# A change to a kernel

A Trainium2 kernel in Tile. Each change is traced through the code before it is run; then its result is given, and at the end why.

## The inputs

From the reference program:

~~~python
D_MODEL = 1024
BATCH = 1
SEQ = 1024
DEPTH = 1
H_R = 8
N_R = 64
C_R = H_R * N_R
DECAY_LORA = 64
AAA_LORA = 64
GATE_LORA = 128
RW_SIZES = (C_R, C_R, C_R, DECAY_LORA, AAA_LORA, GATE_LORA)
RW_COLS = sum(RW_SIZES)
LNX_EPS = 64e-5
H_M = 4
DK_M = 64
DV_M = 128
C_MQK = H_M * DK_M
C_MV = H_M * DV_M
ML_SIZES = (C_MQK, C_MQK, C_MV, C_MV, H_M, H_M)
ML_COLS = sum(ML_SIZES)
QK_CONV = 4
CHUNK = 64
GATE_CAP = 15.0
N_IN = RW_COLS + ML_COLS
D_MIX = C_R + C_MV
D_FF = 2816
FFN_CONV = 3
NORM_EPS = 1e-6
_first_inputs = first_inputs
_narrow_inputs = first_inputs
DEPTH_2 = 2
HEAD_DIM = 64
A_HEADS = 4
B_HEADS = 6
C_Q_HEADS = 6
C_KV_HEADS = 2
C_GROUP = C_Q_HEADS // C_KV_HEADS
A_W = A_HEADS * HEAD_DIM
B_W = B_HEADS * HEAD_DIM
C_W = C_Q_HEADS * HEAD_DIM
C_KV_W = C_KV_HEADS * HEAD_DIM
Q_BLOCK = 128
BAND_BLOCK = 128
SWA_WINDOW = 128
DILATED_PATTERNS = ((128, 1), (512, 4), (2048, 16))
ROPE_THETA = 10000.0
RMS_EPS = 1e-6
IN_COLS = sum(SPLIT_SIZES)
def setup_inputs(seed=0):
    out = dict(first_inputs(seed))
    for name, value in second_inputs(seed + 1).items():
        if name != "x":
            out[name + "_2"] = value
    return out
def setup_inputs(seed=0):
    import zlib
    import numpy as np
    out = dict(_drawn_inputs(seed))
    spreads = {}
    factors = {'norm_g_2': 6.837, 'b_forget_2': 4.22, 'sinks_2': 8.0}
    for name, (base, spread) in spreads.items():
        noise = np.random.default_rng([zlib.crc32(name.encode()), seed]).standard_normal(out[name].shape)
        drawn = base * np.exp(spread * noise) if base else spread * noise
        out[name] = __import__('jax').numpy.asarray(drawn.astype(out[name].dtype))
    for name, factor in factors.items():
        out[name] = (out[name] * factor).astype(out[name].dtype)
    return out
~~~

## The kernel

This version passes the check below. Parts that the changes do not touch are left out, as marked.

~~~python
import math
from contextlib import ExitStack, contextmanager
import numpy as np
import concourse.bacc as bacc
import concourse.bass as bass
import concourse.tile as tile
from concourse import mybir
from concourse.bass_utils import run_bass_kernel_spmd
F32 = mybir.dt.float32
F32R = mybir.dt.float32r
F16 = mybir.dt.float16
BF16 = mybir.dt.bfloat16
I32 = mybir.dt.int32
AF = mybir.ActivationFunctionType
ALU = mybir.AluOpType
AX = mybir.AxisListType
PSUM = bass.MemoryType.PSUM
DRAM = bass.MemoryType.DRAM
T = 1024
D = 1024
NF = 22
NEG = -1.0e30
NW1 = 27
NW2 = 53
_PC = {}
# ... lines 26 to 32 left out
NP = _n
_CC = {}
# ... lines 35 to 40 left out
NC = _n
def constants():
    c = np.zeros((128, NC), np.float32)
    def put(name, a):
        o, w = _CC[name]
        c[:a.shape[0], o:o + w] = a
# ... lines 47 to 85 left out
class Kern:
    def __init__(self, tc, ap, stop=None, dbg=None):
        self.tc, self.nc, self.ap = tc, tc.nc, ap
        self.n = 0
        self.stop, self.dbg = stop, dbg or {}
    def t(self, pool, shape, tag, dt=F32, **kw):
        self.n += 1
        return pool.tile(shape, dt, tag=tag, name=f"{tag}_{self.n}", **kw)
    @contextmanager
    def pools(self, side=None, **kw):
        with ExitStack() as st:
            out = []
            for name, bufs in kw.items():
                self.n += 1
                if name.startswith("ps"):
                    out.append(st.enter_context(self.tc.tile_pool(name=f"{name}{self.n}", bufs=bufs, space=PSUM, side=side)))
                else:
                    out.append(st.enter_context(self.tc.tile_pool(name=f"{name}{self.n}", bufs=bufs, side=side)))
            yield out if len(out) > 1 else out[0]
    def par(self, name, j=0, n=1):
        o, _ = _PC[name]
        return self.pk[:, o + j:o + j + n]
    def cload(self, pool, name, parts=128):
        o, w = _CC[name]
        t = self.t(pool, [parts, w], "c_" + name)
        self.nc.sync.dma_start(t, self.ap["cst"][:parts, o:o + w])
        return t
    def act(self, out, in_, func=AF.Copy, bias=None, scale=1.0, **kw):
        if bias is None:
            self.nc.scalar.activation(out, in_, func, scale=scale, **kw)
        else:
            self.nc.scalar.activation(out, in_, func, bias=bias, scale=scale, **kw)
    def tt(self, out, a, b, op=ALU.mult, eng=None):
        (eng or self.nc.vector).tensor_tensor(out, a, b, op=op)
    def ts(self, out, a, s1, s2=None, op0=ALU.mult, op1=ALU.add, eng=None):
        if s2 is None:
            (eng or self.nc.vector).tensor_scalar(out, a, s1, None, op0=op0)
        else:
            (eng or self.nc.vector).tensor_scalar(out, a, s1, s2, op0=op0, op1=op1)
    def stt(self, out, a, s, b, op0=ALU.mult, op1=ALU.add, **kw):
        self.nc.vector.scalar_tensor_tensor(out, a, s, b, op0=op0, op1=op1, **kw)
    def mm(self, out, lhsT, rhs, start=True, stop=True):
        self.nc.tensor.matmul(out, lhsT, rhs, start=start, stop=stop)
    def tr(self, out, in_, ident):
        self.nc.tensor.transpose(out, in_, ident)
    def rsqrt(self, pool, v, tag):
        sh = list(v.shape)
        y = self.t(pool, sh, tag + "y")
        q = self.t(pool, sh, tag + "q")
        self.ts(y.bitcast(I32), v.bitcast(I32), 1, op0=ALU.logical_shift_right)
        self.ts(y.bitcast(I32), y.bitcast(I32), -1.0, 1597463007.0)
        for _ in range(4):
            self.tt(q, y, y)
            self.stt(q, q, -0.5, v, op0=ALU.mult, op1=ALU.mult)
            self.stt(y, q, 1.5, y, op0=ALU.add, op1=ALU.mult)
        return y
    def wsplit(self, src, n=1024, lo=None):
        raw = self.t(self.wp, [128, 1024], "wraw")
        self.nc.sync.dma_start(raw[:, :n], src)
        hi = self.t(self.wp, [128, 1024], "whi", F32R)
        lw = self.t(self.wp, [128, 1024], "wlo", F32R)
        for o in range(0, n, 512):
            w = min(512, n - o)
            self.act(hi[:, o:o + w], raw[:, o:o + w])
            self.tt(lw[:, o:o + w], raw[:, o:o + w], hi[:, o:o + w], ALU.subtract, eng=lo)
        return hi, lw
    def mm3(self, acc, w, wsl, x, xsl, first, last):
        wh, wl = w[0][wsl], w[1][wsl]
        xh, xl = x[0][xsl], x[1][xsl]
        self.mm(acc, wh, xh, start=first, stop=False)
        self.mm(acc, wh, xl, start=False, stop=False)
        self.mm(acc, wl, xh, start=False, stop=last)
    def proj(self, ps, src, acts, evac, kt=8, tag="acc", lo=None):
        w = self.wsplit(src, kt * 128, lo=lo)
        for hf in range(2):
            acc = self.t(ps, [128, 512], tag)
            for k in range(kt):
                self.mm3(acc, w, np.s_[:, k * 128:(k + 1) * 128], acts[hf], np.s_[:, k, :],
                         k == 0, k == kt - 1)
            evac(hf, acc)
    def new_act(self, pool):
        return (self.t(pool, [128, 8, 512], "act", F32R), self.t(pool, [128, 8, 512], "act", F32R))
    def split(self, hi, lo, src, scale=None, lo_eng=None):
        if scale is None:
            self.act(hi, src)
            self.tt(lo, src, hi, ALU.subtract, eng=lo_eng)
        else:
            self.act(hi, src, scale=scale)
            self.stt(lo, src, scale, hi, op0=ALU.mult, op1=ALU.subtract)
    def run(self):
        tc, nc, ap = self.tc, self.nc, self.ap
        with self.pools(cst=1) as cp:
            self.cp = cp
            self.pk = self.t(cp, [128, NP], "pk")
            nc.sync.dma_start(self.pk, ap["par"])
            self.ident = self.cload(cp, "ident")
            self.ones = self.t(cp, [128, 4], "ones")
            nc.vector.memset(self.ones, 1.0)
            self.identb = self.t(cp, [128, 128], "identb", BF16)
            nc.vector.tensor_copy(self.identb, self.ident)
            self.dp = tc.tile_pool(name="dram", bufs=1, space=DRAM)
            with self.dp as self.dp:
                self.whole()
    def dram(self, shape, tag):
        self.n += 1
        return self.dp.tile(shape, F32, name=f"{tag}_{self.n}", tag=f"{tag}_{self.n}")
    def whole(self):
        with self.pools(wp=2, psp=3) as (self.wp, self.pp):
            yd = [[self.dram([128, 4, 512], "yd") for _ in range(2)] for _ in range(2)]
            self.block1(yd)
    def block1(self, yd):
        nc, ap = self.nc, self.ap
        gR, gK, gV, gL = (self.dram([128, n, T], "pT") for n in (4, 4, 4, 2))
        gQ, gW, gO = (self.dram([128, 4, T], "pT") for _ in range(3))
        gG = self.dram([128, 1, T], "pT")
        where = ([(gR, j) for j in range(4)] + [(gK, j) for j in range(4)] + [(gV, j) for j in range(4)]
                 + [(gL, 0), (gL, 1)] + [(gQ, j) for j in range(4)] + [(gW, j) for j in range(4)]
                 + [(gO, j) for j in range(4)] + [(gG, 0)])
        RW = [12, 13] + list(range(12))
        ML = [26] + list(range(14, 26))
        right = ExitStack()
        with self.pools(stg=2, bcp=1, a1=2) as (stg, bcp, a1):
            BC = self.t(bcp, [128, 2, 512], "BC")
            acts = [None, self.new_act(a1)]
            def unit(j, halves):
                w = self.wsplit(ap["w_in"][j])
                for hf in halves:
                    acc = self.gemm(w, acts[hf])
                    st = self.t(stg, [128, 512], "stage")
                    self.tt(st, acc, BC[:, hf])
                    g, i = where[j]
                    nc.sync.dma_start(g[:, i, hf * 512:hf * 512 + 512], st)
            with self.pools(a0=2) as a0:
                acts[0] = self.new_act(a0)
                with self.pools(x0=4, nrm=2) as (xp, sp):
                    for hf in range(2):
                        self.first_norm(xp, sp, self.pp, hf, acts[hf], BC)
                for j in RW:
                    unit(j, (0,))
                for j in ML:
                    unit(j, (0, 1))
            names = dict(rc=1, rl=2, re=1, ro=1, r2=2, r3=3, rx=1, psm=2, psc=1, pse=1)
            R = dict(zip(names, right.enter_context(self.pools(side="right", **names))))
            rw = self.rwkv(R, gR, gK, gV, gL, yd[0])
            for _ in range(3):
                next(rw)
            self.mlstm(gQ, gW, gO, gG, yd[1])
            for j in RW:
                unit(j, (1,))
        for _ in rw:
            pass
        if self.stop == "mix":
            for i in range(2):
                for hf in range(2):
                    nc.sync.dma_start(
                        self.dbg["yT"].rearrange("(g k p) t -> p g k t", p=128, k=4)[:, i, :, hf * 512:(hf + 1) * 512],
                        yd[i][hf])
            right.close()
            return
        self.rest(yd, right)
    def first_norm(self, xp, sp, ps, hf, acts, BC):
        nc, ap = self.nc, self.ap
        cs = slice(hf * 512, hf * 512 + 512)
        st = self.stats(1)
        g = self.par("norm1", 0, 8)
        for k in range(8):
            x = self.t(xp, [128, 512], "x")
            nc.sync.dma_start(x, ap["xT"][k * 128:(k + 1) * 128, cs])
            self.act(acts[0][:, k], x, scale=g[:, k:k + 1])
            self.stt(acts[1][:, k], x, g[:, k:k + 1], acts[0][:, k], op0=ALU.mult, op1=ALU.subtract)
            self.stat_add(sp, st, x, [None])
        s = self.stat_sum(ps, "p", st)
        v = self.t(sp, [128, 4], "nv")
        self.ts(v, s[:, 0:4], 1.0 / D, 1e-6)
        bc = self.bcast(ps, "p", self.rsqrt(sp, v, "nr"))
        nc.vector.tensor_copy(BC[:, hf], bc)
    def gemm(self, w, act, tag="p"):
        acc = self.t(self.pp, [128, 512], tag)
        for k in range(8):
            self.mm3(acc, w, np.s_[:, k * 128:(k + 1) * 128], act, np.s_[:, k, :], k == 0, k == 7)
        return acc
    def rest(self, yd, right):
        self.psn = None
        ap = self.ap
        xd = [[self.dram([128, 512], "xd") for _ in range(2)] for _ in range(8)]
        F = [None, None]
        with self.pools(acA=2) as self.acA:
            with self.pools(**self.ffn_pools(0)) as P:
                right.close()
                F[0] = self.half1(0, P, self.acA, yd, xd)
                for _ in range(8):
                    next(F[0])
                rs = ExitStack()
                self.acB = rs.enter_context(self.pools(side="right", acB=2))
                with self.pools(side="right", psn=2) as self.psn, self.pools(side="right", **self.ffn_pools(1)) as P1:
                    F[1] = self.half1(1, P1, self.acB, yd, xd)
                    next(F[1])
                    for a0 in F[0]:
                        pass
                    for a1 in F[1]:
                        pass
            acts = [a0, a1]
            self.psn = None
            if self.stop in ("x1", "ffn"):
                rs.close()
                return
            for l in range(2):
                acts, xd = self.layer2(l, acts, xd)
                if self.stop == f"l{l}":
                    break
            rs.close()
    def ffn_pools(self, hf):
        return dict(fx=1, fg=3, fa=1, nrm=1, ol=3, cr=1)
    def half1(self, hf, P, ac, yd, xd):
        nc, ap = self.nc, self.ap
        fx, fg, fa, sp, ol, cr = P
        ps = self.pp
        cs = slice(hf * 512, hf * 512 + 512)
        xs = self.t(fx, [128, 8, 512], "xs")
        y = self.new_act(ac)
        for i in range(2):
            for j in range(4):
                yl = self.t(ol, [128, 512], "xo")
                nc.sync.dma_start(yl, yd[i][hf][:, j])
                self.split(y[0][:, 4 * i + j], y[1][:, 4 * i + j], yl)
        st = self.stats(1)
        self.out_half(ol, sp, self.pp, "p", xs, y, ap["w_out"],
                      lambda c: ap["xT"][c * 128:(c + 1) * 128, cs], st, [None])
        h2 = self.new_act(ac)
        self.norm_fin(sp, self.psn or ps, "n" if self.psn else "p", st, xs, self.par("norm2", 0, 8), h2)
        if self.stop == "x1":
            self.dump(xs, hf)
            yield
            return
        if hf == 0:
            self.carry = self.t(cr, [128, NF, 2], "carry")
        yield
        gf = self.par("normf", 0, 8)
        st = self.stats(2)
        for gi in range(NF // 2):
            G = []
            for f in (2 * gi, 2 * gi + 1):
                a = self.t(fa, [128, 514], "a")
                if hf == 0:
                    nc.vector.memset(a[:, 0:2], 0.0)
                else:
                    nc.vector.tensor_copy(a[:, 0:2], self.carry[:, f])
                acc = self.gemm(self.wsplit(ap["w_up1"][2 * f]), h2)
                self.act(a[:, 2:514], acc)
                if hf == 0:
                    nc.vector.tensor_copy(self.carry[:, f], a[:, 512:514])
                cv = self.t(fa, [128, 512], "cv")
                self.act(cv, a[:, 0:512], AF.Identity, bias=self.par("fb", f), scale=self.par("fw", f))
                for i in (1, 2):
                    self.stt(cv, a[:, i:i + 512], self.par("fw", 22 * i + f), cv)
                self.act(cv, cv, AF.Silu)
                acc = self.gemm(self.wsplit(ap["w_up1"][2 * f + 1]), h2)
                gh = self.t(fg, [128, 512], "gh", F32R)
                gl = self.t(fg, [128, 512], "gl", F32R)
                self.tt(cv, cv, acc)
                self.split(gh, gl, cv)
                G.append((gh, gl))
            for cq in range(2):
                w = self.wsplit(ap["w_dn"][gi * 2 + cq])
                for ci in range(4):
                    acc = self.t(ps, [128, 512], "p")
                    for j in range(2):
                        o = j * 512 + ci * 128
                        self.mm3(acc, w, np.s_[:, o:o + 128], G[j], np.s_[:, :], j == 0, j == 1)
                    c = cq * 4 + ci
                    self.tt(xs[:, c], xs[:, c], acc, ALU.add)
                    if gi == NF // 2 - 1 and self.stop != "ffn":
                        self.stat_add(sp, st, xs[:, c], [None, gf[:, c:c + 1]])
            yield
        if self.stop == "ffn":
            self.dump(xs, hf)
            yield
            return
        gg = self.t(sp, [128, 8], "gg")
        self.tt(gg, gf, self.par("n2", 0, 8))
        s = self.stat_sum(self.psn, "n", st)
        v = self.t(sp, [128, 8], "nv8")
        self.ts(v[:, 0:4], s[:, 0:4], 1.0 / D, 1e-6)
# ... lines 369 to 375 left out
        acts = self.new_act(ac)
        self.scaled(sp, xs, gg, self.bcast(self.psn, "n", rr), acts)
        bc = self.bcast(self.psn, "n", r)
        for c in range(8):
            self.stt(xs[:, c], xs[:, c], gf[:, c:c + 1], bc, op0=ALU.mult, op1=ALU.mult)
            nc.sync.dma_start(xd[c][hf], xs[:, c])
        yield acts
    def dump(self, xs, hf):
        for c in range(8):
            self.nc.sync.dma_start(self.dbg["xT"][c * 128:(c + 1) * 128, hf * 512:hf * 512 + 512], xs[:, c])
    def stats(self, n):
        return [None] * n
    def stat_add(self, sp, st, x, gains):
        for i, g in enumerate(gains):
            sc = 1.0 if g is None else g
            if st[i] is None:
                st[i] = self.t(sp, [128, 512], f"nacc{i}")
                self.act(st[i], x, AF.Square, scale=sc)
            else:
                sq = self.t(sp, [128, 512], "nsq")
                self.act(sq, x, AF.Square, scale=sc)
                self.tt(st[i], st[i], sq, ALU.add)
    def stat_sum(self, ps, tag, st):
        s = self.t(ps, [128, 512], tag)
        for i, acc in enumerate(st):
            for tb in range(4):
                self.mm(s[:, 4 * i + tb:4 * i + tb + 1], acc[:, tb * 128:(tb + 1) * 128], self.ones[:, 0:1])
        return s
    def bcast(self, ps, tag, r):
        bc = self.t(ps, [128, 512], tag)
        for tb in range(4):
            self.mm(bc[:, tb * 128:(tb + 1) * 128], r[:, tb:tb + 1].to_broadcast([128, 128]), self.ident)
        return bc
    def scaled(self, sp, xs, g, bc, acts):
        for k in range(8):
            h = self.t(sp, [128, 512], "nh", bufs=2)
            self.stt(h, xs[:, k], g[:, k:k + 1], bc, op0=ALU.mult, op1=ALU.mult)
            self.split(acts[0][:, k], acts[1][:, k], h)
    def norm_fin(self, sp, ps, tag, st, xs, g, acts):
        s = self.stat_sum(ps, tag, st)
        v = self.t(sp, [128, 4], "nv")
        self.ts(v, s[:, 0:4], 1.0 / D, 1e-6)
        bc = self.bcast(ps, tag, self.rsqrt(sp, v, "nr"))
        self.scaled(sp, xs, g, bc, acts)
    def out_half(self, ol, sp, ps, tag, xs, y, w, xold, st, gains):
        nc = self.nc
        for c in range(8):
            wt = self.wsplit(w[c])
            xo = self.t(ol, [128, 512], "xo")
            nc.sync.dma_start(xo, xold(c))
            acc = self.t(ps, [128, 512], tag)
            for k in range(8):
                self.mm3(acc, wt, np.s_[:, k * 128:(k + 1) * 128], y, np.s_[:, k, :], k == 0, k == 7)
            self.tt(xs[:, c], xo, acc, ALU.add)
            self.stat_add(sp, st, xs[:, c], gains)
    def rwkv(self, R, gR, gK, gV, gL, yd):
        nc, ap = self.nc, self.ap
# ... lines 433 to 460 left out
        S = self.t(R["r2"], [128, 4, 64], "S")
        nc.vector.memset(S, 0.0)
        self.rk = k
        units = {}
        def elementwise(u):
            units[u] = self.rw_elem(R, u, gR, gK, gV, gL)
        def prepare(u):
            units[u].update(self.rw_prep(R, units[u]))
        elementwise(0)
        prepare(0)
        elementwise(1)
        yield
        for u in range(8):
            S, yps = self.rw_chain(R, units[u], S)
            if u + 1 < 8:
                prepare(u + 1)
            self.rw_out(R, units[u], yps, yd, u)
            if u + 2 < 8:
                elementwise(u + 2)
            del units[u]
            yield
    def rw_elem(self, R, u, gR, gK, gV, gL):
        nc = self.nc
        rl, re, r2, r3, pe_ = R["rl"], R["re"], R["r2"], R["r3"], R["pse"]
        kc = self.rk
        gp = nc.gpsimd
        t0 = 128 * u
        def mix(g, n, j0, M, pool=False):
            raw = self.t(rl, [128, 4, 129], "raw")
            if u == 0:
                nc.vector.memset(raw[:, 0:n, 0:1], 0.0)
                nc.sync.dma_start(raw[:, 0:n, 1:129], g[:, :, 0:128])
            else:
                nc.sync.dma_start(raw[:, 0:n], g[:, :, t0 - 1:t0 + 128])
            if pool:
# ... lines 496 to 503 left out
        L = self.t(re, [128, 2, 128], "ML")
        mix(gL, 2, 12, L)
        tw = self.t(re, [64, 128], "tw")
        self.act(tw, L[0:64, 0], AF.Tanh)
        sg = self.t(r3, [128, 128], "sg")
        self.act(sg, L[:, 1], AF.Tanh, scale=0.5)
        self.ts(sg, sg, 0.5, 0.5)
        CUM = self.t(re, [128, 4, 128], "CUM")
        A = self.t(re, [128, 4, 128], "A")
        uw = self.t(pe_, [128, 4, 128], "e")
        for hp in range(4):
            self.mm(uw[:, hp], kc["wup"][0:64, hp * 128:hp * 128 + 128], tw)
        for hp in range(4):
            self.act(CUM[:, hp], uw[:, hp], AF.Tanh, bias=kc["wa0"][:, hp:hp + 1], scale=0.5)
        ua = self.t(pe_, [128, 4, 128], "e")
        for hp in range(4):
            self.mm(ua[:, hp], kc["wup"][64:128, hp * 128:hp * 128 + 128], L[64:128, 0])
        for hp in range(4):
# ... lines 522 to 529 left out
        E1 = self.t(re, [128, 4, 2, 65], "E1")
        nc.vector.memset(E1[:, :, :, 0:1], 1.0)
        self.act(E1[:, :, :, 1:65], ch(CUM), AF.Exp)
        EN = CUM
        self.act(EN, CUM, AF.Exp, scale=-1.0)
        EC = self.t(r3, [128, 2, 4], "EC")
# ... lines 536 to 538 left out
        KA = self.t(re, [128, 4, 128], "KA")
        SQ = self.t(re, [128, 4, 128], "t1")
        for hp in range(4):
# ... lines 542 to 544 left out
        for hp in range(4):
# ... lines 546 to 552 left out
        for hp in range(4):
            self.mm(bc[:, hp], rnb[:, 2 * hp:2 * hp + 2].rearrange("p a b -> p (a b)"), self.ident)
        self.tt(KA, KA, bc)
        AR = self.t(r2, [128, 4, 2, 128], "AR")
        BK = self.t(re, [128, 4, 4, 64], "BK")
# ... lines 558 to 560 left out
        K2 = self.t(re, [128, 4, 128], "t1")
        for hp in range(4):
            self.ts(K2[:, hp], A[:, hp], 1.0, self.par("k_a", hp), op0=ALU.subtract, op1=ALU.mult)
        self.stt(K2, K2, 1.0, Kx, op0=ALU.add, op1=ALU.mult)
        self.tt(BK[:, :, 0:4:3, :], ch(K2), ch(EN), eng=gp)
        Rx = self.t(re, [128, 4, 128], "MK")
        mix(gR, 4, 0, Rx, pool=True)
        self.tt(AR[:, :, :, 64:128], ch(Rx), E1[:, :, :, 1:65], eng=gp)
        V = self.t(re, [128, 4, 128], "V")
        mix(gV, 4, 8, V, pool=True)
        RK = A
        for hp in range(4):
            self.stt(RK[:, hp], Rx[:, hp], self.par("r_k", hp), K2[:, hp], op0=ALU.mult, op1=ALU.mult)
        bp = self.t(pe_, [128, 4, 128], "e")
        self.mm(fl(bp), kc["bones"], fl(RK))
        BON = self.t(r2, [128, 4, 128], "BON")
        self.tt(BON, bp, V)
        return dict(AR=AR, BK=BK, V=V, BON=BON, EC=EC, sg=sg)
    def rw_prep(self, R, U):
        nc = self.nc
        rx, r2, psm = R["rx"], R["r2"], R["psm"]
        kc = self.rk
        gp = nc.gpsimd
        AR, BK, V = U["AR"], U["BK"], U["V"]
        am = kc["am"]
        H = [slice(0, 64), slice(64, 128)]
        fl2 = lambda x: x.rearrange("p a b -> p (a b)")
        AA = self.t(rx, [128, 8, 2, 64], "AA")
        AM = self.t(r2, [128, 8, 2, 64], "AM")
        for hh in range(2):
            for g in range(2):
                apm = self.t(psm, [128, 4, 128], "m")
                for h2 in range(2):
                    for c in range(2):
                        self.mm(apm[:, h2 * 2 + c], fl2(BK[H[hh], 2 * g + h2, 2 * c:2 * c + 2, :]),
                                AR[H[hh], 2 * g + h2, c, :])
                h0 = hh * 4 + 2 * g
                for T_, o in ((AA, 0), (AM, 64)):
                    self.tt(T_[:, h0:h0 + 2].rearrange("p a c t -> p (a c) t"), apm[:, :, o:o + 64],
                            am[:, None, o:o + 64].to_broadcast([128, 4, 64]))
        GA = self.t(rx, [128, 8, 64], "GA", F16)
        GT = self.t(rx, [128, 8, 64], "GT")
        for c in range(2):
            ur = H[1 - c]
            idb = kc["idc"][ur, None, :].to_broadcast([64, 8, 64])
            self.tt(GA[ur], idb, AA[ur, :, c, :], ALU.add)
            self.tt(GT[ur], idb, AA[ur, :, c, :], ALU.subtract, eng=gp)
        def prod(lhs, rhs):
            p = self.t(psm, [128, 8, 64], "m")
            for h in range(8):
                for ur in H:
                    self.mm(p[ur, h], lhs[ur, h], rhs[ur] if len(rhs.shape) == 2 else rhs[ur, h])
            return p
        bc8 = lambda m: m[:, None, :].to_broadcast([128, 8, 64])
        Y = self.t(rx, [128, 8, 64], "Y16", F16)
        self.tt(Y, prod(GA, kc["id16"]), bc8(kc["lvl"][:, 0]))
        X = self.t(rx, [128, 8, 64], "X16", F16)
        self.tt(X, GA, bc8(kc["lvlx"]), eng=gp)
        UV = self.t(r2, [128, 2, 4, 128], "UV")
        pv = self.t(psm, [128, 4, 128], "m")
        for hp in range(4):
            self.tr(pv[:, hp], V[:, hp], self.ident)
        for c in range(2):
            self.act(UV[H[c], c], pv[H[c]])
        BT = self.t(r2, [128, 2, 4, 128], "BT")
        for c in range(2):
            pb = self.t(psm, [128, 4, 128], "m")
            for hp in range(4):
                self.tr(pb[:, hp], fl2(BK[:, hp, 2 * c:2 * c + 2, :]), self.ident)
            self.act(BT[:, c], pb)
        for li in range(1, 6):
            Z = self.t(rx, [128, 8, 64], "Z16", F16)
# ... lines 633 to 635 left out
            if li < 5:
                Y = self.t(rx, [128, 8, 64], "Y16", F16)
                X = self.t(rx, [128, 8, 64], "X16", F16)
            else:
                Y = self.t(rx, [128, 8, 64], "Yf")
                X = self.t(rx, [128, 8, 64], "Xf")
            self.act(Y, py)
            self.act(X, px)
        AV = self.t(r2, [128, 4, 128], "AV")
        pav = self.t(psm, [128, 4, 128], "m")
        for c in range(2):
            for h in range(8):
                hh, hp = h // 4, h % 4
                self.mm(pav[H[1 - c], hp, hh * 64:hh * 64 + 64], AA[H[c], h, c, :], UV[H[c], c, hp, hh * 64:hh * 64 + 64])
        self.act(AV, pav)
        idb = bc8(kc["idc"])
        Xb = self.t(rx, [128, 8, 64], "Xb", BF16)
        gp.tensor_copy(Xb, X)
        E = self.t(rx, [128, 8, 64], "E", BF16)
        self.tt(E, idb, prod(GT, Y), ALU.subtract)
        self.tt(Y, Y, prod(Xb, E), ALU.add)
        self.tt(X, X, prod(E, Xb), ALU.add)
        E = self.t(rx, [128, 8, 64], "E", BF16)
        self.tt(E, idb, prod(GT, Y), ALU.subtract)
        Xb = self.t(rx, [128, 8, 64], "Xb", BF16)
        self.act(Xb, X)
        TT = self.t(r2, [128, 8, 64], "TT")
        self.tt(TT, X, prod(E, Xb), ALU.add)
        return dict(AM=AM, UV=UV, AV=AV, TT=TT, BT=BT)
    def rw_chain(self, R, U, S):
        nc = self.nc
        rx, r2, psc, psu = R["rx"], R["r2"], R["psc"], R["pse"]
        AR, EC, AM, UV, AV, TT, BT = (U[n] for n in ("AR", "EC", "AM", "UV", "AV", "TT", "BT"))
        H = [slice(0, 64), slice(64, 128)]
        P = self.t(psc, [128, 2, 8, 64], "P")
        for c in range(2):
            ur, yr = H[1 - c], H[c]
            for hp in range(4):
                for hh in range(2):
                    self.mm(P[ur, hh, hp], AR[H[hh], hp, c, 0:64], S[H[hh], hp])
            RH = self.t(rx, [128, 4, 2, 64], "RH")
            self.tt(RH[ur].rearrange("p a h t -> p h a t"), P[ur, :, 0:4],
                    AV[ur].rearrange("p a (h t) -> p h a t", t=64), ALU.add)
            pu = self.t(psu, [128, 4, 128], "e")
            for hp in range(4):
                for hh in range(2):
                    self.mm(pu[ur, hp, hh * 64:hh * 64 + 64], TT[ur, hh * 4 + hp], RH[ur, hp, hh])
            self.act(UV[ur, c], pu[ur])
            psn = self.t(psu, [128, 4, 64], "e")
            for hp in range(4):
                for hh in range(2):
                    self.mm(psn[H[hh], hp], BT[:, c, hp, H[hh]], UV[:, c, hp, H[hh]])
            Sn = self.t(r2, [128, 4, 64], "S")
            self.tt(Sn, S, psn, ALU.add)
            self.tt(Sn, Sn, EC[:, c, :, None].to_broadcast([128, 4, 64]))
            for hp in range(4):
                for hh in range(2):
                    self.mm(P[yr, hh, 4 + hp], AR[H[hh], hp, c, 64:128], S[H[hh], hp], True, False)
                    self.mm(P[yr, hh, 4 + hp], AM[:, hh * 4 + hp, c, :], UV[:, c, hp, H[hh]], False, True)
            S = Sn
        YS = self.t(R["ro"], [128, 8, 64], "YS")
        self.act(YS.rearrange("p (a h) t -> p h a t", h=2), P[:, :, 4:8])
        return S, YS
    def rw_out(self, R, U, YS, yd, u):
        nc = self.nc
        ro, pe_ = R["ro"], R["pse"]
        gp = nc.gpsimd
        mu = self.t(ro, [128, 8], "ymu")
        nc.vector.tensor_reduce(mu, YS, axis=AX.X, op=ALU.add)
        self.ts(mu, mu, 1.0 / 64)
        self.tt(YS, YS, mu[:, :, None].to_broadcast([128, 8, 64]), ALU.subtract, eng=gp)
        YQ = self.t(ro, [128, 8, 64], "YQ")
        self.act(YQ, YS, AF.Square)
        va = self.t(ro, [128, 8], "yva")
        nc.vector.tensor_reduce(va, YQ, axis=AX.X, op=ALU.add)
        self.ts(va, va, 1.0 / 64, 64e-5)
        rs = self.rsqrt(ro, va, "yr")
        self.tt(YS, YS, rs[:, :, None].to_broadcast([128, 8, 64]), eng=gp)
        pyt = self.t(pe_, [128, 4, 128], "e")
        for hp in range(4):
            self.tr(pyt[:, hp], YS[:, 2 * hp:2 * hp + 2].rearrange("p a b -> p (a b)"), self.ident)
        YO = self.t(ro, [128, 4, 128], "YQ")
        for hp in range(4):
            self.act(YO[:, hp], pyt[:, hp], AF.Identity, bias=self.par("lnx_b", hp), scale=self.par("lnx_w", hp))
        self.tt(YO, YO, U["BON"], ALU.add, eng=gp)
        pg = self.t(pe_, [128, 4, 128], "e")
        for hp in range(4):
            self.mm(pg[:, hp], self.rk["wug"][:, hp * 128:(hp + 1) * 128], U["sg"])
        self.tt(YO, YO, pg)
        nc.sync.dma_start(yd[u // 4][:, :, u % 4 * 128:u % 4 * 128 + 128], YO)
    def log1p(self, pool, e, tag):
        sh = list(e.shape)
        d = self.t(pool, sh, tag + "d")
        self.ts(d, e, 2.0, op0=ALU.add)
        self.nc.vector.reciprocal(d, d)
        s = self.t(pool, sh, tag + "s")
        self.tt(s, e, d)
        s2 = self.t(pool, sh, tag + "s2")
        self.tt(s2, s, s)
        p = self.t(pool, sh, tag + "p")
        self.ts(p, s2, 1.0 / 17)
        for k in (15, 13, 11, 9, 7, 5, 3):
            self.stt(p, p, 1.0 / k, s2, op0=ALU.add, op1=ALU.mult)
        self.stt(p, p, 1.0, s, op0=ALU.add, op1=ALU.mult)
        self.ts(p, p, 2.0)
        return p
    def mlstm(self, gQ, gW, gO, gG, yd):
        psm = self.pp
        with self.pools(mc=1) as mc:
            with self.pools(mr=1) as mr:
                G = self.ml_gates(mc, mr, psm, gG)
            with self.pools(mx=1, my=2) as (mx, my):
                self.ml_blocks(mc, mx, my, psm, G, gQ, gW, gO, yd)
    def ml_gates(self, mc, mr, psm, gG):
        nc, ap = self.nc, self.ap
        trikf = self.cload(mr, "trik")
        trik = self.t(mc, [128, 128], "trikb", BF16)
        nc.vector.tensor_copy(trik, trikf)
        sel4 = self.cload(mc, "sel4", 4)
        g0 = self.t(mr, [128, 2, 32], "g0")
        for i in range(2):
            for h in range(4):
                nc.sync.dma_start(g0[h * 32:(h + 1) * 32, i],
                                  gG[4 * i + h:4 * i + h + 1, 0].rearrange("h (b t) -> (h b) t", t=32))
# ... lines 760 to 776 left out
        I, LF, Mx = (self.t(mr, [4, T], n) for n in ("gI", "gF", "gM"))
# ... lines 778 to 782 left out
        nc.vector.tensor_tensor_scan(Mx, LF, I, 0.0, op0=ALU.add, op1=ALU.max)
        BM = self.t(mc, [4, T], "BM")
        nc.vector.tensor_tensor_scan(BM, msk.rearrange("p a b -> p (a b)"), LF, 0.0, op0=ALU.mult, op1=ALU.add)
        blk = lambda x: x.rearrange("p (c t) -> p c t", t=128)
        TK = self.t(mc, [128, 8, 4, 4], "TK")
        DEC = self.t(mc, [128, 4, 8], "DEC")
        def tokens(i, q):
            ptk = self.t(psm, [128, 8, 4], "p")
            for tb in range(8):
                self.tr(ptk[:, tb], q[:, tb * 128:(tb + 1) * 128], self.ident[0:4, 0:4])
            nc.vector.tensor_copy(TK[:, :, i], ptk)
# ... lines 794 to 815 left out
    def ml_blocks(self, mc, mx, my, psm, G, gQ, gW, gO, yd):
# ... lines 817 to 820 left out
        C = self.t(my, [128, 2, 130], "C")
        nc.vector.memset(C, 0.0)
        for tb in range(8):
# ... lines 824 to 838 left out
            QK = self.t(my, [128, 4, 128], "QK")
# ... lines 840 to 848 left out
            SO = self.t(mx, [128, 4, 128], "SO")
# ... lines 850 to 852 left out
            DT = self.t(mx, [128, 4, 128], "DT")
            pb = self.t(psm, [128, 512], "p")
            for h in range(4):
                self.mm(pb[:, h * 128:(h + 1) * 128], sel4[:, h * 128:(h + 1) * 128], BM[:, ts_], True, False)
                self.mm(pb[:, h * 128:(h + 1) * 128], self.identb, trik, False, True)
            for h in range(4):
                self.act(DT[:, h], pb[:, h * 128:(h + 1) * 128], AF.Exp, bias=TK[:, tb, 0, h:h + 1])
            pk = self.t(psm, [128, 2, 128], "p")
            for j in range(2):
                self.tr(pk[:, j], QK[:, 2 + j], self.ident)
            KW = self.t(mx, [128, 4, 64], "KW")
            self.tt(KW, pk.rearrange("p j (h d) -> p (j h) d", d=64),
                    TK[:, tb, 1, :, None].to_broadcast([128, 4, 64]))
            SD = self.t(mx, [128, 4, 128], "SD")
            for i in range(2):
                pr = slice(i * 64, i * 64 + 64)
                pst = self.t(psm, [128, 2, 128], "p")
                for h2 in range(2):
                    self.mm(pst[:, h2], QK[pr, 2 + h2], QK[pr, h2])
                self.stt(SD[:, i:4:2], pst, 0.125, DT[:, i:4:2], op0=ALU.mult, op1=ALU.mult)
            NUM = self.t(mx, [128, 4, 130], "NUM")
            for i in range(2):
                pr = slice(i * 64, i * 64 + 64)
                pq = self.t(psm, [128, 2, 130], "p")
                for h2 in range(2):
                    self.mm(pq[:, h2, 0:129], QK[pr, h2], C[pr, h2, 0:129])
# ... lines 879 to 881 left out
            Cn = self.t(my, [128, 2, 130], "C")
            pcs = self.t(psm, [128, 2, 130], "p")
            for h in range(4):
                h2, i = h // 2, h % 2
# ... lines 886 to 890 left out
            for h2 in range(2):
                pn = self.t(psm, [128, 2, 130], "p")
                for i in range(2):
                    self.mm(pn[:, i, 0:129], SD[:, h2 * 2 + i], V1[:, h2 * 2 + i, 0:129])
                self.tt(NUM[:, 2 * h2:2 * h2 + 2, 0:129], NUM[:, 2 * h2:2 * h2 + 2, 0:129], pn[:, :, 0:129], ALU.add)
            C = Cn
            den = self.t(mx, [128, 4, 1], "den")
            self.stt(den, NUM[:, :, 128:129], -1.0, NUM[:, :, 128:129], op0=ALU.mult, op1=ALU.max)
            self.tt(den, den, TK[:, tb, 2, :, None], ALU.max)
            nc.vector.reciprocal(den, den)
            HN = self.t(mx, [128, 4, 128], "HN")
            self.tt(HN, NUM[:, :, 0:128], den.to_broadcast([128, 4, 128]))
            SQ = self.t(mx, [128, 4, 128], "th")
            self.act(SQ, HN, AF.Square)
            va = self.t(mx, [128, 4], "va")
            nc.vector.tensor_reduce(va, SQ, axis=AX.X, op=ALU.add)
            self.ts(va, va, 1.0 / 128, 1e-6)
            rs = self.rsqrt(mx, va, "mr")
            self.tt(HN, HN, rs[:, :, None].to_broadcast([128, 4, 128]))
            ph = self.t(psm, [128, 4, 128], "p")
            for h in range(4):
                self.tr(ph[:, h], HN[:, h], self.ident)
            YO = self.t(mx, [128, 4, 128], "YO")
            for h in range(4):
                self.act(YO[:, h], ph[:, h], scale=self.par("mh", h))
            self.tt(YO, YO, SO)
            nc.sync.dma_start(yd[tb // 4][:, :, tb % 4 * 128:tb % 4 * 128 + 128], YO)
    def proj_group(self, units, acts):
        ws = [self.wsplit(src) for src, _ in units]
        for hf in range(2):
            for w, (_, evac) in zip(ws, units):
                acc = self.t(self.pp, [128, 512], "p")
                for k in range(8):
                    self.mm3(acc, w, np.s_[:, k * 128:(k + 1) * 128], acts[hf], np.s_[:, k, :], k == 0, k == 7)
                evac(hf, acc)
    def layer2(self, l, acts, xd):
        nc, ap = self.nc, self.ap
        W = ap["w_in2"][l]
        yd = [self.dram([128, T], "yd") for _ in range(8)]
        with self.pools(side="right", ac1=1, at=2, as_=3, ap=2, av=2, ak=2, psS=2, pst=2, pso=1) as P:
            self.attn(l, acts, yd, P)
        if self.stop == f"att{l}":
            for c in range(8):
                nc.sync.dma_start(self.dbg["yT"][c * 128:(c + 1) * 128], yd[c])
        with self.pools(side="right", m2=1) as m2p:
            m2 = [(self.t(m2p, [128, 8, 512], "mh", F32R), self.t(m2p, [128, 8, 512], "ml", F32R)), None]
            with self.pools(gm=1) as gm:
                mg = self.t(gm, [128, 8, T], "mg")
                with self.pools(side="right", gy=4, gs=2, psg=5) as (gy, gs, ps):
                    self.gates(l, acts, yd, mg, gy, gs, ps, m2[0])
                m2[1] = self.new_act(self.acB)
                for k in range(8):
                    self.split(m2[1][0][:, k], m2[1][1][:, k], mg[:, k, 512:1024], scale=0.5)
            with self.pools(side="right", xs=2, ol=3, nrm=2, pso=5) as (xp, ol, sp, ps):
                acts2, xd2 = [None, None], None
                if l == 0:
                    xd2 = [[self.dram([128, 512], "xd") for _ in range(2)] for _ in range(8)]
                for hf in range(2):
                    cs = slice(hf * 512, hf * 512 + 512)
                    st = self.stats(1)
                    xs = self.t(xp, [128, 8, 512], "xs")
                    self.out_half(ol, sp, ps, "acc", xs, m2[hf], ap["w_out2"][l], lambda c: xd[c][hf], st, [None])
                    if l == 0:
                        for c in range(8):
                            nc.sync.dma_start(xd2[c][hf], xs[:, c])
                        acts2[hf] = self.new_act(self.acB if hf else self.acA)
                        self.norm_fin(sp, ps, "acc", st, xs, self.par("n2", 8, 8), acts2[hf])
                    else:
                        s = self.stat_sum(ps, "acc", st)
                        v = self.t(sp, [128, 4], "nv")
                        self.ts(v, s[:, 0:4], 1.0 / D, 1e-6)
                        bc = self.bcast(ps, "acc", self.rsqrt(sp, v, "nr"))
                        g = self.par("final", 0, 8)
                        for c in range(8):
                            self.stt(xs[:, c], xs[:, c], g[:, c:c + 1], bc, op0=ALU.mult, op1=ALU.mult)
                            nc.sync.dma_start(ap["out"][c * 128:(c + 1) * 128, cs], xs[:, c])
        return acts2, xd2
    def gates(self, l, acts, yd, mg, gy, gs, ps, m2):
        nc, ap = self.nc, self.ap
        W = ap["w_in2"][l]
        br = ((2, 3, ap["w_brb"][l], 1), (0, 2, ap["w_bra"][l], 0), (5, 3, ap["w_brc"][l], 2))
        for b_, (y0, ny, wb, bi) in enumerate(br):
            Y = []
            for j in range(ny):
                yr = self.t(gs, [128, T], "yr")
                nc.sync.dma_start(yr, yd[y0 + j])
                yh = self.t(gy, [128, T], "yh", F32R)
                yl = self.t(gy, [128, T], "yl", F32R)
                self.split(yh, yl, yr)
                Y.append((yh, yl))
            nct = 4 if ny == 2 else 2
            wt = None
            for c in range(8):
                if c % nct == 0:
                    wt = self.wsplit(wb[c // nct], ny * nct * 128)
                ths = []
                def ev_g(hf, acc):
                    th = self.t(gs, [128, 512], "th", bufs=3)
                    self.act(th, acc, AF.Tanh, scale=0.5)
                    ths.append(th)
                self.proj(self.pp, W[_G0 + bi * 8 + c], acts, ev_g, tag="p")
                for hf in range(2):
                    cs = slice(hf * 512, hf * 512 + 512)
                    acc = self.t(ps, [128, 512], "acc")
                    for j in range(ny):
                        o = j * nct * 128 + (c % nct) * 128
                        self.mm3(acc, wt, np.s_[:, o:o + 128], Y[j], np.s_[:, cs], j == 0, j == ny - 1)
                    if b_ == 0:
                        self.stt(mg[:, c, cs], ths[hf], 1.0, acc, op0=ALU.add, op1=ALU.mult)
                    else:
                        self.stt(ths[hf], ths[hf], 1.0, acc, op0=ALU.add, op1=ALU.mult)
                        self.tt(mg[:, c, cs], mg[:, c, cs], ths[hf], ALU.add)
                        if b_ == 2 and hf == 0:
                            self.split(m2[0][:, c], m2[1][:, c], mg[:, c, cs], scale=0.5)
    def attn(self, l, acts, yd, P):
        nc, ap = self.nc, self.ap
        c1, at, ast, app, av, ak, psS, pst, pso = P
        W = ap["w_in2"][l]
        stripb = self.cload(c1, "stripb")
# ... lines 1010 to 1019 left out
        def heads(units, rope, scale, kind):
            if kind == "q":
                QA = self.t(ak, [128, T], "QA", F32R)
                QB = self.t(ak, [128, T], "QB", F32R)
# ... lines 1024 to 1056 left out
        def vtok():
            V = self.t(av, [128, 8, 128], "V")
            def ev(hf, acc):
                vf = self.t(at, [128, 512], "qf", bufs=3)
                self.act(vf, acc)
                pv = self.t(pst, [128, 4, 128], "t")
                for i in range(4):
                    self.tr(pv[:, i], vf[:, i * 128:(i + 1) * 128], self.ident)
                self.act(V[:, hf * 4:hf * 4 + 4], pv)
            return ev, V
        def silu(p):
            sz = self.t(app, [128, T], "sz", bufs=1)
            def ev(hf, acc):
                cs = slice(hf * 512, hf * 512 + 512)
                self.act(sz[:, cs], acc, AF.Tanh, scale=0.5)
                self.stt(sz[:, cs], sz[:, cs], 1.0, acc, op0=ALU.add, op1=ALU.mult)
            return ev, sz
        def attend(Q, Ks, V, vcol, strips, nkb0, diag, tq, sinks=None):
            ON = []
# ... lines 1076 to 1131 left out
            def ev_f(hf, acc):
                self.act(fr[:, hf * 512:hf * 512 + 512], acc)
# ... lines 1134 to 1161 left out
        def project(kind, hp):
# ... lines 1163 to 1174 left out
            if kind == "C":
                if hp == 0:
                    shared["K"], shared["V"] = K, V
                K, V = shared["K"], shared["V"]
# ... lines 1179 to 1202 left out
        for p, (kind, hp) in enumerate(pairs):
# ... lines 1204 to 1215 left out
IN_SHAPES = {
# ... lines 1217 to 1222 left out
def _units(w, kt, nc_):
    k, c = w.shape
    n = c // (nc_ * 128)
    return np.ascontiguousarray(
        w.reshape(kt, 128, n, nc_ * 128).transpose(2, 1, 0, 3).reshape(n, 128, kt * nc_ * 128))
# ... lines 1228 to 1231 left out
    def put(name, a):
        c, w = _PC[name]
        par[:, c:c + w] = np.asarray(a).reshape(-1, 128).T
# ... lines 1235 to 1247 left out
    wp = np.zeros((1024, NW1 * 128), np.float32)
# ... lines 1249 to 1261 left out
        qa, ka, va, fa, za, qb, kb, vb, zb, qc, kc, vc, zc, ga, gb, gc = s
# ... lines 1263 to 1271 left out
def kernel(**inputs):
    arrays = layout(inputs)
    nc = bacc.Bacc("TRN2", target_bir_lowering=False, num_devices=1)
    ap = {n: nc.dram_tensor("in_" + n, s, F32, kind="ExternalInput").ap() for n, s in IN_SHAPES.items()}
    ap["out"] = nc.dram_tensor("out", (D, T), F32, kind="ExternalOutput").ap()
    with tile.TileContext(nc, schedule_with_timeline_sim=True) as tc:
        Kern(tc, ap).run()
    r = run_bass_kernel_spmd(nc, [{"in_" + n: arrays[n] for n in IN_SHAPES}], core_ids=[0])
    return np.ascontiguousarray(r.results[0]["out"].T).reshape(1, T, D)
~~~

## The check

Each version is built for the chip and then run in the instruction-level simulator with its race detector on. The run must end, and the outputs must be finite and agree with the reference within bounds. A version can fail by a data race, a semaphore race, a deadlock, NaN or inf, wrong values, a read of memory that it has not written, or a refusal by the build. The simulator fills memory that was never written with NaN and refuses most reads of bytes that still belong to an earlier tile. Tile gives a tile its slot at its first write; tiles of one tag take their slots in the order in which the code first writes them, while other ready work may be reordered; a deadlock over slots is found when the kernel is built.

## Change 1, to the kernel above

~~~diff
--- before.py
+++ after.py
@@ -190,7 +190,7 @@
         self.n += 1
         return self.dp.tile(shape, F32, name=f"{tag}_{self.n}", tag=f"{tag}_{self.n}")
     def whole(self):
-        with self.pools(wp=2, psp=3) as (self.wp, self.pp):
+        with self.pools(wp=2, psp=2) as (self.wp, self.pp):
             yd = [[self.dram([128, 4, 512], "yd") for _ in range(2)] for _ in range(2)]
             self.block1(yd)
     def block1(self, yd):
@@ -295,10 +295,10 @@
                     break
             rs.close()
     def ffn_pools(self, hf):
-        return dict(fx=1, fg=3, fa=1, nrm=1, ol=3, cr=1)
+        return dict(fx=1, fg=3, fa=1, nrm=1, ol=3, cr=1, psd=1 if hf == 0 else 2)
     def half1(self, hf, P, ac, yd, xd):
         nc, ap = self.nc, self.ap
-        fx, fg, fa, sp, ol, cr = P
+        fx, fg, fa, sp, ol, cr, psd = P
         ps = self.pp
         cs = slice(hf * 512, hf * 512 + 512)
         xs = self.t(fx, [128, 8, 512], "xs")
@@ -348,7 +348,7 @@
             for cq in range(2):
                 w = self.wsplit(ap["w_dn"][gi * 2 + cq])
                 for ci in range(4):
-                    acc = self.t(ps, [128, 512], "p")
+                    acc = self.t(psd, [128, 512], "d")
                     for j in range(2):
                         o = j * 512 + ci * 128
                         self.mm3(acc, w, np.s_[:, o:o + 128], G[j], np.s_[:, :], j == 0, j == 1)
@@ -474,9 +474,9 @@
             S, yps = self.rw_chain(R, units[u], S)
             if u + 1 < 8:
                 prepare(u + 1)
-            self.rw_out(R, units[u], yps, yd, u)
             if u + 2 < 8:
                 elementwise(u + 2)
+            self.rw_out(R, units[u], yps, yd, u)
             del units[u]
             yield
     def rw_elem(self, R, u, gR, gK, gV, gL):
@@ -664,7 +664,7 @@
         return dict(AM=AM, UV=UV, AV=AV, TT=TT, BT=BT)
     def rw_chain(self, R, U, S):
         nc = self.nc
-        rx, r2, psc, psu = R["rx"], R["r2"], R["psc"], R["pse"]
+        rx, r2, psc = R["rx"], R["r2"], R["psc"]
         AR, EC, AM, UV, AV, TT, BT = (U[n] for n in ("AR", "EC", "AM", "UV", "AV", "TT", "BT"))
         H = [slice(0, 64), slice(64, 128)]
         P = self.t(psc, [128, 2, 8, 64], "P")
@@ -676,17 +676,15 @@
             RH = self.t(rx, [128, 4, 2, 64], "RH")
             self.tt(RH[ur].rearrange("p a h t -> p h a t"), P[ur, :, 0:4],
                     AV[ur].rearrange("p a (h t) -> p h a t", t=64), ALU.add)
-            pu = self.t(psu, [128, 4, 128], "e")
             for hp in range(4):
                 for hh in range(2):
-                    self.mm(pu[ur, hp, hh * 64:hh * 64 + 64], TT[ur, hh * 4 + hp], RH[ur, hp, hh])
-            self.act(UV[ur, c], pu[ur])
-            psn = self.t(psu, [128, 4, 64], "e")
+                    self.mm(P[ur, hh, hp], TT[ur, hh * 4 + hp], RH[ur, hp, hh])
+            self.act(UV[ur, c].rearrange("p a (h t) -> p h a t", t=64), P[ur, :, 0:4])
             for hp in range(4):
                 for hh in range(2):
-                    self.mm(psn[H[hh], hp], BT[:, c, hp, H[hh]], UV[:, c, hp, H[hh]])
+                    self.mm(P[H[hh], 0, hp], BT[:, c, hp, H[hh]], UV[:, c, hp, H[hh]])
             Sn = self.t(r2, [128, 4, 64], "S")
-            self.tt(Sn, S, psn, ALU.add)
+            self.tt(Sn, S, P[:, 0, 0:4], ALU.add)
             self.tt(Sn, Sn, EC[:, c, :, None].to_broadcast([128, 4, 64]))
             for hp in range(4):
                 for hh in range(2):
@@ -740,8 +738,7 @@
         self.ts(p, p, 2.0)
         return p
     def mlstm(self, gQ, gW, gO, gG, yd):
-        psm = self.pp
-        with self.pools(mc=1) as mc:
+        with self.pools(mc=1, psl=1) as (mc, psm):
             with self.pools(mr=1) as mr:
                 G = self.ml_gates(mc, mr, psm, gG)
             with self.pools(mx=1, my=2) as (mx, my):
@@ -927,7 +924,7 @@
         nc, ap = self.nc, self.ap
         W = ap["w_in2"][l]
         yd = [self.dram([128, T], "yd") for _ in range(8)]
-        with self.pools(side="right", ac1=1, at=2, as_=3, ap=2, av=2, ak=2, psS=2, pst=2, pso=1) as P:
+        with self.pools(side="right", ac1=1, at=2, as_=3, ap=2, av=2, ak=2, psS=2, pst=2, pso=2) as P:
             self.attn(l, acts, yd, P)
         if self.stop == f"att{l}":
             for c in range(8):
@@ -936,12 +933,12 @@
             m2 = [(self.t(m2p, [128, 8, 512], "mh", F32R), self.t(m2p, [128, 8, 512], "ml", F32R)), None]
             with self.pools(gm=1) as gm:
                 mg = self.t(gm, [128, 8, T], "mg")
-                with self.pools(side="right", gy=4, gs=2, psg=5) as (gy, gs, ps):
+                with self.pools(side="right", gy=4, gs=2, psg=6) as (gy, gs, ps):
                     self.gates(l, acts, yd, mg, gy, gs, ps, m2[0])
                 m2[1] = self.new_act(self.acB)
                 for k in range(8):
                     self.split(m2[1][0][:, k], m2[1][1][:, k], mg[:, k, 512:1024], scale=0.5)
-            with self.pools(side="right", xs=2, ol=3, nrm=2, pso=5) as (xp, ol, sp, ps):
+            with self.pools(side="right", xs=2, ol=3, nrm=2, pso=6) as (xp, ol, sp, ps):
                 acts2, xd2 = [None, None], None
                 if l == 0:
                     xd2 = [[self.dram([128, 512], "xd") for _ in range(2)] for _ in range(8)]
~~~

### Trace

1. The diff, in order.
   - `psp` goes from 3 to 2: tag "p" has two banks.
   - `ffn_pools` gains `psd` (1 or 2), and `half1` unpacks seven pools; the down-projection accumulator becomes tag "d".
   - In `rwkv`, `self.rw_out(R, units[u], ...)` moves behind `elementwise(u + 2)`.
   - `rw_chain` drops `pu` and `psn` (tag "e") and writes both products into `P`, columns 0:4.
   - `mlstm` takes its own pool `psl=1`.
   - In `layer2`, `pso` goes 1 to 2, `psg` 5 to 6, and the second `pso` 5 to 6.

2. Do the PSUM banks still fit? `P` is [128, 2, 8, 64] in fp32, 4096 bytes, so two banks.
   - During the mixers: pp 2 + psm 2 + psc 2 + pse 1 + psl 1 = 8.
   - When `rest` opens `ffn_pools(0)` before `right.close()`: 2 + 1 + 5 = 8, with psl already closed.
   - With the second half open: 2 + 1 + 2 (psn) + 2 = 7.
   - Attention: the old sum 3 + 2 + 2 + 1 = 8 allows one bank per slot, so the new sum is 2 + 2 + 2 + 2 = 8.
   - Gates and output: 2 + 6 = 8 each. All fit.

3. Does `half1` get its pools in the right order? The dict order is fx, fg, fa, nrm, ol, cr, psd and the unpacking is `fx, fg, fa, sp, ol, cr, psd`. The name starts with "ps", so it is PSUM. One "d" tile is written by six matmuls, read by `self.tt(xs[:, c], xs[:, c], acc, ALU.add)`, then freed before the next. One slot is enough.

4. Can two "p" slots block? `gemm` holds one until its evacuation. `norm_fin` reads `s` into `v`, then `bcast` takes the other slot. Printed users never need three.

5. Can one slot in `mlstm` block? `pb` is read by the Exp, then come `pk`, `pst`, `pn` and `ph`, each read before the next tile's first write. The readers of `pq` and `pcs` lie in lines left out (879 to 881, 886 to 890), as do parts of `ml_gates`; nothing is concluded from them.

6. `rw_chain`, c=0: ur is partitions 64 to 127, yr is 0 to 63. The AR matmuls write `P[ur, hh, hp]`, and RH reads `P[ur, :, 0:4]`. The TT matmuls need RH, so their overwrite follows that read. The Copy maps `P[ur, hh, hp, t]` to `UV[ur, c, hp, hh*64+t]`, as `pu` did, with both views [64, 2, 4, 64]. The BT matmuls need UV, so they follow the Copy; `Sn` reads `P[:, 0, 0:4]`, [128, 4, 64], which they wrote whole.

7. Do the new start=True writes damage the y sums? The Trainium skill's PSUM page says such a write clears the written-bits of the bank over the touched quadrants, and leaves data. BT matmuls touch bank 0 on all four quadrants. In code they stand before the y pairs of the same c. TensorE accesses to one bank of a tile keep queue order under Tile, and the tile's bank tracking also holds the y matmuls in bank 0 behind the read by `Sn`. At c=1, the clear hits c=0's finished sums, whose data stays. No partial sum is open at a clear.

8. Different row tiles in one bank? TT at c=0 uses rows 64 to 127 and writes banks 0 and 1, where AR rows 0 to 63 wrote bank 0. RH waits for all AR results and TT waits for RH, so the two never overlap. At c=1 the same data chain applies with rows swapped. This closes on data dependence.

9. Now the moved `rw_out`. What does it read that `elementwise(u + 2)` allocates again? It reads `U["BON"]`, `U["sg"]`, and YS.
   - `sg` is in `r3`, three slots: sg_0, sg_1 and sg_2 coexist.
   - YS is in `ro`, which `rw_elem` is not seen to use.
   - `BON = self.t(r2, [128, 4, 128], "BON")` is in `r2`, with `r2=2`.
   Before the loop, `elementwise(0)` and `elementwise(1)` fill both slots with BON_0 and BON_1. In trip u=0, `elementwise(2)` reaches `self.tt(BON, bp, V)`, the first write of BON_2. It needs the slot of BON_0, whose last reader is `self.tt(YO, YO, U["BON"], ALU.add, eng=gp)` in `rw_out(0)`, now later in the code.

10. Can the scheduler run `rw_out(0)` ahead, which would free BON_0? Its first steps can go ahead: the mean, the square, and `rsqrt` use only `ro`. Then `pyt = self.t(pe_, [128, 4, 128], "e")` needs a slot of tag "e" in `pse`, and `names` gives `pse=1`. The preceding "e" tile in code is `bp` of `elementwise(2)`: `bp = self.t(pe_, [128, 4, 128], "e")`, written by `self.mm(fl(bp), kc["bones"], fl(RK))`. Tiles of one tag are first written in code order, so `pyt` cannot overtake `bp`.

11. The waits then close into a ring at u=0:
    - BON_2's first write waits for BON_0's release.
    - BON_0's release waits for the GpSimd add into YO.
    - That add needs YO, made by the Identity activations from `pyt`.
    - `pyt`'s first transpose waits for `bp` to be released.
    - `bp`'s reader is `self.tt(BON, bp, V)`, BON_2's first write.
    Does any member have another slot? BON has two, held by BON_0 and BON_1. BON_1 is read only in `rw_out(1)`, a trip later and behind more "e" tiles. Tag "e" has one. The ring does not open.

12. Was the ring absent before? There `rw_out(0)` stood before `elementwise(2)`, so `pyt` and `pg` took "e" before `bp`, and BON_0 was free by BON_2's write. Removing `pu` and `psn` from "e" takes users out of that tag but leaves `bp` before `pyt`.

13. Other tags of the moved call: AR_0 is last read in `rw_chain(0)`, before `elementwise(2)`, so AR_2 has a slot. EC has three slots. Only BON is held across the move.

14. Weighing: bank counts, the `P` reuse, and the new pools hold on the printed lines. The BON and "e" ring depends on no timing; it arises at trip u=0 on every schedule and concerns slots, so it should be found when the kernel is built, before any value is computed. The forecast is a deadlock.

Verdict before the run: it deadlocks (chance of passing: 3 in 100).

### Result

The version deadlocked.

~~~text
DeadlockException: Deadlock detected!
Tile sg_546_3733 (needed by I-3734, InstActivation from kernel.py::115) is waiting for a slot of tag 'sg' of pool 'r3239' (bufs=3); all of that tag's slots are held by sg_262_1687, sg_350_2293, sg_444_2991.
Tile MK_567_3827 (needed by I-3830, InstTensorTensor from kernel.py::119) is waiting for a slot of tag 'MK' of pool 're236' (bufs=1); all of that tag's slots are held by MK_554_3766.
Tile e_476_3132 (needed by I-3133, InstMatmult from kernel.py::130) is waiting for a slot of tag 'e' of pool 'pse243' (bufs=1); all of that tag's slots are held by e_469_3102.
Tile BON_470_3104 (needed by I-3105, InstTensorTensor from kernel.py::119) is waiting for a slot of tag 'BON' of pool 'r2238' (bufs=2); all of that tag's slots are held by BON_288_1803, BON_376_2406.
Tile raw_992_6192 (needed by I-6193, InstDMACopy from kernel.py::494) is waiting for a slot of tag 'raw' of pool 'rl235' (bufs=2); all of that tag's slots are held by raw_568_3828, raw_570_3835.
Tile E1_1000_6227 (needed by I-6228, InstMemset from kernel.py::531) is waiting for a slot of tag 'E1' of pool 're236' (bufs=1); all of that tag's slots are held by E1_552_3760.
Tile V_569_3834 (needed by I-3837, InstTensorTensor from kernel.py::119) is waiting for a slot of tag 'V' of pool 're236' (bufs=1); all of that tag's slots are held by V_467_3092.
Tile YS_484_3243 (needed by I-3244, InstActivation from kernel.py::115) is waiting for a slot of tag 'YS' of pool 'ro237' (bufs=1); all of that tag's slots are held by YS_382_2501.
Tile P_927_5617 (needed by I-5618, InstMatmult from kernel.py::128) is waiting for a slot of tag 'P' of pool 'psc242' (bufs=1); all of that tag's slots are held by P_479_3150.
Tile whi_1469_9506 (needed by I-9508, InstActivation from kernel.py::115) is waiting for a slot of tag 'whi' of pool 'wp6' (bufs=2); all of that tag's slots are held by whi_1457_9429, whi_1463_9467.
[cut]
~~~

## Trying a fix

Steps 9 to 11 found this ring. `BON_470_3104` waits on `BON_288_1803` and `BON_376_2406` (bufs=2); `e_476_3132` waits on `e_469_3102` (bufs=1), the `bp` of that BON. The other waits trail behind; the list is cut. A third BON slot keeps the moved call.

~~~diff
--- before.py
+++ after.py
@@ -574,5 +574,5 @@
         bp = self.t(pe_, [128, 4, 128], "e")
         self.mm(fl(bp), kc["bones"], fl(RK))
-        BON = self.t(r2, [128, 4, 128], "BON")
+        BON = self.t(r2, [128, 4, 128], "BON", bufs=3)
         self.tt(BON, bp, V)
         return dict(AR=AR, BK=BK, V=V, BON=BON, EC=EC, sg=sg)
@@ -642,5 +642,5 @@
             self.act(Y, py)
             self.act(X, px)
-        AV = self.t(r2, [128, 4, 128], "AV")
+        AV = self.t(r2, [128, 4, 128], "AV", bufs=1)
         pav = self.t(psm, [128, 4, 128], "m")
         for c in range(2):
~~~

With three slots, BON_2 has a free one and each later BON waits only for a `rw_out` already earlier in code. The extra 2 KiB per partition is paid by AV: its only reader, `rw_chain(u)`, precedes `prepare(u + 1)`, so one slot cannot close a ring. SBUF demand stays level. The remaining risks are the `psl=1` users on left-out lines, the two "p" slots and the reused columns of `P`, which the deadlock hid. A pass is likelier than not. Chance of passing: 77 in 100.

The patched version passed the check.

The run confirms that the ring closed by BON and "e" was the only fault the check found, and that both lines build and pass together; the patched version was not run on a chip. The third BON slot cures it and keeps the moved call. The single AV slot gives up an overlap: `self.act(AV, pav)` for the next unit must wait for `rw_chain` to finish reading AV. No run tested whether the space it saves was needed.

## Why change 1 failed

The deciding rule is stated with the check: a tile takes its slot at its first write, and tiles of one tag are first written in code order. The slot counts come from the code. In the original order, `pyt` and `pg` took "e" before `bp`, and BON_0 was released before BON_2's write, so two BON slots were enough.

On a chip. The build stops while the instructions are being ordered, so no program exists and nothing reaches a chip.

On a chip. The build stops while the instructions are being ordered, so no program exists and nothing reaches a chip.

The trace in hindsight. The forecast was right, and steps 9 to 11 decided it. Step 13 is false in "Only BON is held across the move": `U["sg"]` is also read in `rw_out`, so sg_0 is held too. Its tag has three slots, as step 9 had counted, and the third elementwise gets sg_444_2991; the waiting sg_546_3733 belongs to the fourth.

Step 5 left the readers of `pq` and `pcs` open because those lines are left out. The failure does not test them; the patched version keeps `psl=1` and passes the check. It also keeps the reuse of `P`, the moved call and the new bank counts, so the simulator raises no objection there.

To carry over. When a consumer is moved behind a later producer in a software-pipelined loop, count the live tiles of every tag it reads against that tag's slots. Then check whether the consumer itself needs a slot of a tag whose slots are all held by tiles that wait on the blocked producer, or whose next first write in code order is itself blocked; the tag may have one slot, as "e" has here, or several.
